# Gated linear attention, mLSTM, product-key expert and attention blocks on 256 tokens

A Trainium2 kernel in Tile, and a series of changes to it. Each change is traced through the code, then its result is given.

The kernel runs mixers, a product-key expert layer (`peer`) and two attention blocks; weights stream through `raw`, `wH` and `wL` slots as high and low halves that `mm3` multiplies on TensorE. In `peer`, `u_tile` fills `acts` with the scores of all experts, and the generator `extract` picks each token's scores into `act` with a one-hot matmul, in two steps for each of 64 blocks of four tokens. `weights` turns `act` into `Z`, GpSimd gathers the expert rows into `vrow` tiles, and matmuls accumulate them into four PSUM banks, one 32-partition quadrant for each group. When `extract` is finished the `acts` pools close, and `context` is traced in between the remaining blocks on the freed bytes. Tile orders all engines through the tiles they share and through the slots of each tag.

## The inputs

The reference program's inputs, by name, type and shape:

~~~text
x: float32 [1, 256, 1024]
c: float32 [1, 1024]
ctx: float32 [1, 256, 1024]
c_ctx: float32 [1024]
w_mod: float32 [1, 1024, 6144]
b_mod: float32 [1, 6144]
norm1_g: float32 [1, 1024]
w_in: float32 [1, 1024, 3632]
ml_conv_w: float32 [1, 3, 1024]
ml_gate_b: float32 [1, 16]
ml_norm_g: float32 [1, 512]
gla_lr_w2: float32 [1, 2, 16, 256]
gla_alpha_b: float32 [1, 2, 256]
gla_norm_g: float32 [1, 512]
w_out: float32 [1, 1024, 1024]
norm2_g: float32 [1, 1024]
peer_wq: float32 [1, 1024, 2048]
peer_keys: float32 [1, 8, 2, 128, 128]
peer_u: float32 [1, 16384, 1024]
peer_v: float32 [1, 16384, 1024]
norm_f_g: float32 [1024]
c_2: float32 [1, 1024]
ctx_2: float32 [1, 256, 1024]
c_ctx_2: float32 [1024]
norm_gain_2: float32 [2, 1024]
w_mod_2: float32 [2, 1024, 3072]
b_mod_2: float32 [2, 3072]
w_in_2: float32 [2, 1024, 2816]
att_q_gain_2: float32 [2, 64]
att_k_gain_2: float32 [2, 64]
pool_w_2: float32 [2, 4, 64, 64]
pool_scale_2: float32 [2, 256]
na_q_gain_2: float32 [2, 64]
na_k_gain_2: float32 [2, 64]
na_rpb_2: float32 [2, 4, 15, 31]
w_out_2: float32 [2, 1024, 1024]
~~~

## The kernel

This version passes the check below. Parts that the changes do not touch are left out, as marked.

~~~python
from contextlib import ExitStack
from itertools import islice
import numpy as np
import concourse.bass as bass
import concourse.tile as tile
from concourse import mybir
F32 = mybir.dt.float32
F32R = mybir.dt.float32r
BF16 = mybir.dt.bfloat16
I32 = mybir.dt.int32
U32 = mybir.dt.uint32
AF = mybir.ActivationFunctionType
ALU = mybir.AluOpType
AX = mybir.AxisListType
PSUM = bass.MemoryType.PSUM
EPS = 1e-6
P = 128
T = 256
D = 1024
NEG = -1e30
PAIRS = [(a, b) for a in range(16) for b in range(16 // (a + 1))]
NC = len(PAIRS)
def cand_runs():
    runs, col, a = [], 0, 0
    while a < 16:
        nb = 16 // (a + 1)
        n = 1
        while a + n < 16 and 16 // (a + n + 1) == nb:
            n += 1
        runs.append((col, a, n, nb))
        col += n * nb
        a += n
    return runs
class Builder:
    def __init__(self, tc, A, out, dbg=None, stop=None):
        self.tc, self.nc, self.A, self.out = tc, tc.nc, A, out
        self.dbg_t, self.stop, self.acc_tag = dbg or {}, stop, "acc"
        self.plan, self.ready1 = [], []
        self.pin = self.pin_in = lambda ins: ins
    def dbg(self, name, ap):
        if name in self.dbg_t:
            self.nc.gpsimd.dma_start(self.dbg_t[name], ap)
    def load(self, pool, shape, name, src=None, eng=None, dtype=F32, **kw):
        t = pool.tile(shape, dtype, name=name, **kw)
        (eng or self.nc.scalar).dma_start(t, self.A[name] if src is None else src)
        return t
    def rsqrt(self, pool, v, n, scale, tag, mul=1.0):
        nc = self.nc
        x, y = [pool.tile([P, n], F32, name=f"rs{i}_{tag}", tag=f"rs{i}_{tag}", bufs=2)
                for i in "xy"] if pool else (v, v)
        nc.vector.tensor_scalar(x, v, scale / mul ** 2, EPS / mul ** 2, op0=ALU.mult, op1=ALU.add)
        nc.gpsimd.tensor_tensor(y, x, self.half[:, :n], op=ALU.pow)
        return y
    def split(self, src, low=None):
        nc = self.nc
        raw = self.st.tile([P, 1024], F32, name="raw", tag="raw", bufs=self.nraw)
        self.pin_in(nc.sync.dma_start(raw, src))
        H = self.st.tile([P, 1024], F32R, name="wH", tag="wH", bufs=self.nsplit)
        L = self.st.tile([P, 1024], F32R, name="wL", tag="wL", bufs=self.nsplit)
        self.pin(nc.scalar.copy(H, raw))
        self.pin((low or nc.vector).tensor_sub(L, raw, H.bitcast(F32)))
        return H, L
    def piece(self, src, low=None):
        if self.ready1:
            r = self.ready1.pop(0)
        else:
            r = self.split(src, low)
        if self.plan and not self.ready1:
            self.ready1.append(self.split(self.plan.pop(0)))
        for g, n in self.side:
            for _ in range(n):
                next(g, None)
        return r
    def stream(self, nsplit, nraw):
        self.nsplit, self.nraw, self.side = nsplit, nraw, []
        p = self.tc.tile_pool(name="stream", bufs=1, reuse_waits="tile")
        return p
    def finish(self):
        gens = [g for g, _ in self.side]
        self.side = []
        while gens:
            for g in list(gens):
                try:
                    next(g)
                except StopIteration:
                    gens.remove(g)
    def mm3(self, ps, a, b, start, stop):
        mm = self.nc.tensor.matmul
        mm(ps, a[0], b[1], start=start, stop=False)
        mm(ps, a[0], b[0], start=False, stop=False)
        mm(ps, a[1], b[0], start=False, stop=stop)
    def acc(self, shape=(P, 512), name="acc"):
        return self.pp.tile(list(shape), F32, name=name, tag=self.acc_tag, bufs=4)
    def ps(self, shape=(P, 512), name="ps"):
        return self.pp.tile(list(shape), F32, name=name, tag="ps", bufs=4)
    def run(self, gen):
        while True:
            try:
                next(gen)
            except StopIteration as e:
                return e.value
# ... lines 102 to 121 left out
    def T_gen(self, src, h, spans, n=512):
        kk = 1024 // n
        out = [self.acc((P, c1 - c0)) for c0, c1 in spans]
        for j in range(8 // kk):
            H, L = self.piece(src[j])
# ... lines 127 to 134 left out
    def proj_tok(self, *a, **k):
        return self.run(self.tok_gen(*a, **k))
    def proj_T(self, *a, **k):
        return self.run(self.T_gen(*a, **k))
    def cond(self, name, n):
        nc = self.nc
        raw = self.load(self.cp, [P, 8, 2], name)
        c = self.cp.tile([P, 8, n], F32, name=name + "P", tag="condP", bufs=1)
        nc.gpsimd.memset(c, 0.0)
        self.silu2(c[:, :, 0:2], raw, raw)
        nc.vector.tensor_scalar(c[:, :, 0:2], c[:, :, 0:2], 0.5, None, op0=ALU.mult)
        return c
    def silu2(self, dst, src, x):
        self.nc.scalar.activation(dst, src, AF.Tanh, scale=0.5)
        self.nc.vector.scalar_tensor_tensor(dst, dst, 1.0, x, op0=ALU.add, op1=ALU.mult)
    def mod_raw(self, src):
        raw = self.mp.tile([P, 1024], F32, name="mraw", tag="mraw", bufs=self.nmraw)
        self.pin_in(self.nc.sync.dma_start(raw, src))
        return raw
    def mod_gen(self, cond, src, got):
# ... lines 155 to 166 left out
        m = self.mp.tile([P, 512], F32, name="modP", tag="modP", bufs=self.nmod)
# ... lines 168 to 170 left out
    def mod_pool(self, pool, nmod, nmraw):
        self.mp, self.nmod, self.nmraw = pool, nmod, nmraw
    def mod_cols(self, dst, m, bias):
        nc = self.nc
        n = dst.shape[2]
        ps = self.ps((P, 4, 2), name="mcps")
        for b in range(4):
            nc.tensor.matmul(ps[:, b], m[:, b * P:(b + 1) * P], self.sel2, start=True, stop=True)
        nc.vector.tensor_tensor(dst, ps[:, :, 0:n], bias[:, :, None].to_broadcast([P, 4, n]), op=ALU.add)
    def row(self, dst, cols):
        nc = self.nc
        d = self.mp.tile([P, 4, P], F32, name="modR", tag="mraw", bufs=self.nmraw)
# ... lines 183 to 188 left out
    def rms_unit(self, pool, x, xn=None, junk=None, ms=None):
        nc = self.nc
        if ms is not None:
            if xn is None:
                xn = pool.tile([P, 2, D], F32, name="nxn", tag="nxn", bufs=1)
            for tb in range(2):
                r = pool.tile([P, 1], F32, name="nr", tag="nr", bufs=2)
# ... lines 196 to 200 left out
        ss = pool.tile([P, 2], F32, name="nss", tag="nss", bufs=2)
        if xn is None:
            xn = pool.tile([P, 2, D], F32, name="nxn", tag="nxn", bufs=1)
# ... lines 204 to 220 left out
    def affine(self, pool, src, k, A, B, h, c0):
        nc = self.nc
        d0, d1 = h[0][:, k, c0:c0 + T], h[1][:, k, c0:c0 + T]
        hf = pool.tile([P, T], F32, name="nhf", tag="nhf", bufs=3)
        nc.scalar.activation(d0, src, AF.Identity, scale=A(k), bias=B(k))
        nc.vector.tensor_scalar(hf, src, A(k), B(k), op0=ALU.mult, op1=ALU.add)
        (nc.gpsimd if k % 2 else nc.vector).tensor_sub(d1, hf, d0.bitcast(F32))
    def norm_gen(self, pool, xn, A, B, h):
        for kp, ps in self.flips(xn):
            for kk in range(2):
                self.affine(pool, ps[:, kk], 2 * kp + kk, A, B, h, 0)
            yield
    def build(self):
        with ExitStack() as es:
            pool = lambda name, bufs=1, **kw: es.enter_context(self.tc.tile_pool(name=name, bufs=bufs, **kw))
# ... lines 236 to 248 left out
    def consts(self):
# ... lines 250 to 252 left out
        self.one = cp.tile([P, 1], F32, name="one")
# ... lines 254 to 256 left out
        self.ms = cp.tile([P, 2, 2], F32, name="ms")
        self.half = cp.tile([P, 16], F32, name="half")
        nc.gpsimd.memset(self.half, -0.5)
        self.bp, self.Kc = None, []
        self.mcols = [cp.tile([P, 2, 8, 2], F32, name=f"mc{l}") for l in range(2)]
    def mixers(self):
        nc, tc, A = self.nc, self.tc, self.A
        es = ExitStack()
        pool = lambda name, s=es, **kw: s.enter_context(tc.tile_pool(name=name, bufs=1, reuse_waits="tile", **kw))
        with es:
# ... lines 267 to 269 left out
            h = [hp.tile([P, 8, 512], F32R, name=f"hT{i}") for i in range(2)]
# ... lines 271 to 285 left out
            self.g1 = mo.tile([P, D], F32, name="g1row")
# ... lines 287 to 293 left out
            mixT = [tp.tile([P, 8, T], F32R, name=f"mixT{i}") for i in range(2)]
# ... lines 295 to 307 left out
    def add_out(self, pool, src, h, x, g, dst=None, low=None, late=None, ms=None):
        nc = self.nc
        def add(c, out):
            cs = slice(c * 512, (c + 1) * 512)
            for tb in range(2):
                t = pool.tile([P, 512], F32, name="aot", tag="gated", bufs=2)
# ... lines 314 to 326 left out
    def mod(self, c, dst):
        return self.mod_gen(self.cd, self.A["w_mod"][c],
                            lambda m: self.mod_cols(dst, m, self.bcol[:, 4 * c:4 * c + 4]))
    def front(self, h):
        nc, tc, A = self.nc, self.tc, self.A
        m1, m2 = (self.cp.tile([P, 2, 8, 2], F32, name=f"m{i}") for i in (1, 2))
        a1 = self.cp.tile([P, 8, 2], F32, name="a1")
        self.a2, self.m2 = self.cp.tile([P, 8], F32, name="a2"), m2
        with tc.tile_pool(name="np", bufs=1, side="right") as npool:
# ... lines 336 to 339 left out
            ctx = npool.tile([P, 2, D], F32, name="ctx")
            xT = npool.tile([P, 2, 8, T], F32, name="xT")
            n1g = self.load(self.cp, [P, 8], "norm1_g")
            def unit(i):
                two = lambda t: t.rearrange("p (a k) t -> p a (k t)", a=2)
                to, junk = (ctx, two(h[0][:, 0:4])) if i else (two(xT[:, 1]), None)
                for kp, ps in self.flips(self.rms_unit(npool, (self.x, ctx)[i], to, junk)):
                    (nc.scalar.copy if kp % 2 else nc.vector.tensor_copy)(xT[:, i, 2 * kp:2 * kp + 2], ps)
# ... lines 348 to 359 left out
            def go(g, n):
                for _ in range(n):
                    next(g, None)
# ... lines 363 to 378 left out
    def later(self):
# ... lines 380 to 387 left out
        g, self.g2c = [self.cp.tile([P, 8, 1], F32, name=f"g{j}c") for j in (1, 2)]
# ... lines 389 to 395 left out
    def w_in(self, mx, h, first):
        nc, A = self.nc, self.A
        L, LC = (0, T), (0, 512)
        four, two = [0, P, 2 * P, 3 * P], [0, P]
        if not first:
            o = self.proj_tok(A["w_gr"], h, two)
            self.gr = mx.tile([P, 2, 512], F32, name="gr")
# ... lines 403 to 406 left out
            self.mo = mx.tile([P, 2, 512], F32, name="mo")
# ... lines 408 to 411 left out
        self.gkT = mx.tile([P, 2, 512], F32, name="gkT")
        self.gqT = mx.tile([P, 2, T], F32, name="gqT")
# ... lines 414 to 418 left out
        self.xg = mx.tile([P, 512], F32, name="xg")
        nc.vector.tensor_scalar(self.xg, misc, gb, None, op0=ALU.add)
        o = self.proj_tok(A["w_gv"], h, four)
        self.gv = mx.tile([P, 4, 512], F32, name="gv")
# ... lines 423 to 425 left out
        self.kT = mx.tile([P, 4, 512], F32, name="kT")
        self.qT = mx.tile([P, 4, T], F32, name="qT")
        def conv(dst, ps, b, lat, ctx):
            w = lambda j: cw[:, b, j:j + 1]
            y = mx.tile([P, 512], F32, name="cvy", tag="cvy", bufs=2)
# ... lines 431 to 447 left out
        self.v1 = mx.tile([P, 4, 4, P + 1], F32, name="v1")
# ... lines 449 to 453 left out
    def head_norm(self, pool, src, gain, tag, mul, sq=("hsq", 1)):
        nc = self.nc
        sq = pool.tile([P, 4, P], F32, name="hsq", tag=sq[0], bufs=sq[1])
        nc.scalar.activation(sq, src, AF.Square)
        ss = pool.tile([P, 4], F32, name="hss", tag="hss", bufs=2)
# ... lines 459 to 463 left out
    def gla(self, gp):
# ... lines 465 to 469 left out
        reset = gp.tile([P, 513], F32, name="reset")
        nc.gpsimd.memset(reset, 1.0)
        nc.gpsimd.memset(reset[:, 0::64], 0.0)
        AT = [gp.tile([P, 2, 2, P], F32, name=f"gAT{hh}") for hh in range(2)]
# ... lines 474 to 480 left out
        for d in range(2):
            for blk in range(2):
                ps = self.ps(name="alps")
                nc.tensor.matmul(ps, lrw[:, d, blk * P:(blk + 1) * P], self.xg, start=True, stop=True)
                xa = gp.tile([P, 512], F32, name="xa", tag="xa", bufs=4)
                t = gp.tile([P, 512], F32, name="lst", tag="lst", bufs=4)
# ... lines 487 to 489 left out
        self.mls = self.mx.tile([64, 512], F32, name="mls")
# ... lines 491 to 502 left out
        for d in range(2):
            rev = (lambda a: a) if d == 0 else (lambda a: a[:, ::-1])
            rp, ep = (32, 63) if d == 0 else (31, 0)
            for blk in range(2):
# ... lines 507 to 513 left out
                dq = gp.tile([P, T], F32, name="dq", tag="dq", bufs=2)
                nc.vector.tensor_sub(f3(dq), b3[:, 0:4], c64(b3[:, 0:4, rp:rp + 1], 4))
                de = gp.tile([P, 512], F32, name="de", tag="xa", bufs=4)
                nc.vector.tensor_sub(f3(de), c64(b3[:, :, ep:ep + 1], 8), b3)
                ex = gp.tile([P, 3, T], F32, name="gex", tag="gex", bufs=2)
# ... lines 519 to 522 left out
                Dk = gp.tile([P, 8], F32, name="gD", tag="gD", bufs=2)
# ... lines 524 to 526 left out
                qt[d, blk] = gp.tile([P, T], F32, name=f"qt{d}{blk}")
                kt[d, blk] = gp.tile([P, T], F32, name=f"kt{d}{blk}")
                qs[d, blk] = gp.tile([P, T], F32, name=f"qs{d}{blk}")
# ... lines 530 to 539 left out
                ks = gp.tile([P, 4, P], F32, name="ks", tag="lst", bufs=4)
                nc.scalar.copy(ks, tp)
                S = gp.tile([P, 4, P], F32, name=f"SS{d}{blk}")
# ... lines 543 to 545 left out
                for i, c in enumerate(order[:7]):
# ... lines 547 to 554 left out
                    cur = S[:, nxt] if i >= 3 else gp.tile([P, P], F32, name="Srun", tag=f"Srun{d}{blk}", bufs=2)
# ... lines 556 to 563 left out
        self.glh = self.mx.tile([P, 2, 512], F32, name="glh")
# ... lines 565 to 593 left out
    def ml_scans(self, gp):
        nc = self.nc
        ls = self.mls
        ig = gp.tile([P, 512], F32, name="mlig", tag="lst", bufs=4)[0:64]
# ... lines 598 to 600 left out
        b = gp.tile([P, 512], F32, name="mlb", tag="lst", bufs=4)[0:64]
        r = ls
        one = gp.tile([64, 1], F32, name="mlone")
        nc.gpsimd.memset(one, 1.0)
        um = gp.tile([P, 512], F32, name="um", tag="lst", bufs=4)
# ... lines 606 to 622 left out
        umT = self.umT = self.mx.tile([P, 4, P], F32, name="umT")
        nc.vector.tensor_copy(umT, tp)
        en = self.mlen = self.mx.tile([P, 2, 64], F32, name="mlen")
        nc.scalar.activation(en, umT[:, 0:2, 64:], AF.Exp, scale=-1.0)
    def mlstm(self, lp):
# ... lines 628 to 631 left out
        hml = lp.tile([P, 2, 4, P], F32, name="hml")
        for h in range(4):
# ... lines 634 to 642 left out
            E = []
            for d in range(2):
                nc.tensor.matmul(rb[:, d], self.ident[0:64, 32 * d + h:32 * d + h + 1].to_broadcast([64, P]),
                                 r[:, 0:T], start=True, stop=True)
                e = lp.tile([P, 4, T], F32, name="mlE", tag="mlE", bufs=2)
# ... lines 648 to 666 left out
            for tb in range(2):
# ... lines 668 to 673 left out
                dn = lp.tile([P, 2, 1], F32, name="mldn", tag="mldn", bufs=3)
# ... lines 675 to 687 left out
    def topk(self, pool, tb, S, sel, at, far):
        nc = self.nc
        V, X = nc.vector, AX.X
        t_ = lambda shape, name, dt=F32, bufs=1: pool.tile(shape, dt, name=name, tag=name, bufs=bufs)
# ... lines 692 to 753 left out
    def peer(self):
        nc, tc, A = self.nc, self.tc, self.A
        R0 = 72
        with ExitStack() as es:
            pool = lambda name, s=es, **kw: s.enter_context(
                tc.tile_pool(name=name, bufs=1, reuse_waits="tile", **kw))
# ... lines 760 to 762 left out
            identb = pe.tile([P, P], BF16, name="identb")
            nc.vector.tensor_copy(identb, self.ident)
            sel = pe.tile([P, 2, T], F32, name="sel")
            at = pe.tile([P, T], U32, name="at")
            far = pe.tile([P, 2, P], BF16, name="far")
            hp = pool("h2")
            hv = lambda name, dt: hp.tile([P, 1024], dt, name=name, tag="hv", bufs=4)
            h2 = [[hv(f"h2T{i}{j}", F32R).rearrange("p (k t) -> p k t", t=T) for j in range(2)]
                  for i in range(2)]
            ea = ExitStack()
            acts = [pool("ATa", ea, side="right").tile([P, T, R0], F32, name="ATa")]
            with tc.tile_pool(name="np2", bufs=1, reuse_waits="tile") as npool:
# ... lines 775 to 780 left out
            def h2_gen(src, c0):
                out = [self.acc((P, T)) for _ in range(4)]
                for j in range(4):
                    H, L = self.piece(src[j])
                    for b, o in enumerate(out):
                        for k in range(2):
                            kg, s = 2 * j + k, k * 512 + b * P
# ... lines 788 to 790 left out
            def u_tile(i1):
                H, L = self.piece(A["u"][i1])
                ps = self.acc((P, T), name="ups")
                for k in range(8):
                    self.mm3(ps, (H[:, k * P:(k + 1) * P], L[:, k * P:(k + 1) * P]),
                             (h2[0][k // 4][:, k % 4], h2[1][k // 4][:, k % 4]), k == 0, k == 7)
                nc.scalar.copy(acts[0][:, :, i1] if i1 < R0 else acts[1][:, :, i1 - R0], ps)
            with ExitStack() as et:
                tk = pool("tk", et)
                S = [tk.tile([P, 16, P], F32, name=f"S{tb}") for tb in range(2)]
                with tc.tile_pool(name="qk", bufs=1, reuse_waits="tile") as qk:
                    keys = self.load(qk, [P, 16, P], "keys")
                    qT = qk.tile([P, 16, T], F32, name="pqT")
                    for c in range(4):
# ... lines 805 to 807 left out
                        for tb in range(2):
                            ps = self.ps((P, 4, P), name="scps")
                            for b in range(4):
                                nc.tensor.matmul(ps[:, b], qT[:, 4 * c + b, tb * P:(tb + 1) * P],
                                                 keys[:, 4 * c + b], start=True, stop=True)
                            nc.scalar.copy(S[tb][:, 4 * c:4 * c + 4], ps)
                gens = [self.topk(tk, tb, S[tb], sel, at, far) for tb in range(2)]
                def both():
                    for g in gens:
                        yield from g
                self.mod_pool(pool("tkm", et), 1, 4)
                it = both()
                for i1 in range(R0):
                    if i1 == 4:
                        self.pin_in = self.tc.keep_in_program_order
                        self.cd2 = self.cond("cond2", 32)
                        mods = self.mods2()
                    u_tile(i1)
                    for _ in range(1 + i1 % 2):
                        next(it, None)
                    if i1 >= 4:
                        next(mods, None)
                self.pin_in = lambda ins: ins
                self.run(it)
                self.run(mods)
            zp = pool("zv")
            eb = ExitStack()
            acts.append(pool("ATb", eb).tile([P, T, P - R0], F32, name="ATb"))
            for i1 in range(R0, P):
                u_tile(i1)
            toks = [(b // 32, [32 * g + b % 32 for g in range(4)]) for b in range(64)]
            act = zp.tile([P, T], F32, name="act")
            junk = zp.tile([P, P], F32, name="junk")
            rows = A["v"].rearrange("a b d -> (a b) d")
            def extract():
                for tb, ts in toks:
                    ps = self.ps((P, 4, P), name="farps")
                    for i, t in enumerate(ts):
                        nc.tensor.matmul(ps[:, i], identb[:, t:t + 1].to_broadcast([P, P]), far[:, tb],
                                         start=True, stop=True)
                    oh = zp.tile([P, 4, P], F32, name="oh", tag="oh", bufs=2)
                    nc.vector.tensor_scalar(oh, ps, place, None, op0=ALU.is_equal)
                    yield
                    pm = self.ps((P, 4, P), name="pmps")
                    for i, t in enumerate(ts):
                        for a, r0, r1 in ((acts[0], 0, R0), (acts[1], R0, P)):
                            nc.tensor.matmul(pm[:, i, r0:r1], oh[:, i], a[:, tb * P + t], start=True, stop=True)
                    for i, t in enumerate(ts):
                        c = tb * P + t
                        nc.vector.scalar_tensor_tensor(junk, self.iota, sel[:, 0, c:c + 1], pm[:, i],
                                                       op0=ALU.is_equal, op1=ALU.mult, accum_out=act[:, c:c + 1])
                    yield
            def weights(b0, n):
                tb, q = b0 // 32, b0 % 32
                v = lambda t: t.rearrange("p (g b) -> p b g", g=4)[:, q:q + n]
                ts = slice(tb * P, (tb + 1) * P)
                w = zp.tile([P, 4, 4], F32, name="w", tag="w", bufs=2)[:, :n]
                nc.scalar.activation(w, v(act[:, ts]), AF.Gelu)
                nc.vector.tensor_tensor(w, w, v(sel[:, 1, ts]), op=ALU.mult)
                m = zp.tile([P, 4, 32], F32, name="zm", tag="zm", bufs=1)[:, :n]
                nc.vector.tensor_tensor(m, self.iota[:, None, 0:32].to_broadcast([P, n, 32]),
                                        self.iota[:, q:q + n, None].to_broadcast([P, n, 32]), op=ALU.is_equal)
                Z = zp.tile([P, 4, 4, 32], F32, name="Z", tag="Z", bufs=2)[:, :n]
                nc.vector.tensor_tensor(Z, m[:, :, None, :].to_broadcast([P, n, 4, 32]),
                                        w[:, :, :, None].to_broadcast([P, n, 4, 32]), op=ALU.mult)
                return Z
            out = [self.acc(name="vacc") for _ in range(4)]
            self.acc_tag = "ps"
            ex, ctx = extract(), None
            chunks = [(0, 2), (2, 2)] + [(4 * i, 4) for i in range(1, 16)]
            done = 0
            e2 = ExitStack()
            for b0, n in chunks:
                while done < 2 * (b0 + n) and next(ex, True) is None:
                    done += 1
                Z = weights(b0, n)
                for b in range(b0, b0 + n):
                    tb, ts = toks[b]
                    V = []
                    for t in ts:
                        c = tb * P + t
                        v = (hv("vrow", F32) if ctx is None or t // 32 % 2 else
                             gx.tile([P, 1024], F32, name="vrow", tag="gx", bufs=4))
                        nc.gpsimd.indirect_dma_start(
                            v, None, rows, bass.IndirectOffsetOnAxis(ap=at[:, c:c + 1], axis=0))
                        V.append(v)
                    for dh in range(2):
                        for g, v in enumerate(V):
                            nc.tensor.matmul(out[2 * tb + dh][32 * g:32 * g + 32], Z[:, b - b0, g],
                                             v[:, dh * 512:(dh + 1) * 512], start=b % 32 == 0, stop=b % 32 == 31,
                                             tile_position=(0, 32 * g))
                    if ctx is None:
                        for _ in range(6):
                            if next(ex, True) is None:
                                done += 1
                        if done == 128:
                            next(ex, None)
                            eb.close()
                            ea.close()
                            gx = pool("gx", e2)
                            self.mod_pool(gx, 1, 1)
                            rows2 = self.rows2()
                            self.open2()
                            self.run(rows2)
                            ctx = self.context()
                    else:
                        for _ in range(3):
                            next(ctx, None)
            self.run(ctx)
            e2.close()
            return out
    def cols2(self, l):
        for c in range(4):
            yield from self.mod2(l, c, self.mcols[l][:, c // 2, c % 2 * 4:c % 2 * 4 + 4])
    def mod2(self, l, c, dst):
        return self.mod_gen(self.cd2, self.A["w_mod_2"][l, c],
                            lambda m: self.mod_cols(dst, m, self.bcol2[:, l, 4 * c:4 * c + 4]))
    def scale2(self, l):
        self.nc.vector.scalar_tensor_tensor(self.a[l], self.mcols[l][:, 1], 1.0,
                                            self.gain2[:, l, :, None].to_broadcast([P, 8, 2]),
                                            op0=ALU.add, op1=ALU.mult)
    def mods2(self):
        for l in range(2):
            yield from self.cols2(l)
        self.gc = [self.cp.tile([P, 8, n], F32, name=f"gc{j}") for j, n in enumerate((2, 1))]
        for c in range(2):
            for l in range(2):
                yield from self.mod2(l, 4 + c, self.gc[l][:, 4 * c:4 * c + 4])
    def rows2(self):
        gc = self.gc
        for c in range(2):
            b, d = slice(4 * c, 4 * c + 4), slice(512 * c, 512 * (c + 1))
            self.row(self.g2[c], self.g2c[:, b, 0])
            yield
            for g, cols in zip(self.gates[0] + self.gates[1], (gc[0][:, b, 0], gc[0][:, b, 1], gc[1][:, b, 0])):
                self.row(g[:, d], cols)
                yield
    def open2(self):
        nc = self.nc
        bp = self.bp = self.es2.enter_context(
            self.tc.tile_pool(name="b2", bufs=1, side="right", reuse_waits="tile"))
        self.g2 = [bp.tile([P, 512], F32, name="g2row", tag="gated", bufs=2) for _ in range(2)]
        self.gates = [[bp.tile([P, D], F32, name=f"gate{l}{i}") for i in range(2 - l)] for l in range(2)]
        self.gain2 = self.load(bp, [P, 2, 8], "norm_gain_2")
        self.rope = self.load(bp, [P, 2, 2, 64], "rope")
        self.a = [bp.tile([P, 8, 2], F32, name=f"b2a{l}") for l in range(2)]
        for l in range(2):
            self.scale2(l)
        return bp
    def pool2(self, es, name, side="left"):
        return es.enter_context(self.tc.tile_pool(name=name, bufs=1, side=side, reuse_waits="tile"))
    def first_norm(self, pool, out):
        nc, x = self.nc, self.x
        row = self.load(pool, [P, D], "normf", src=self.A["normf"].to_broadcast([P, D]))
        xn = pool.tile([P, 2, D], F32, name="fxn")
        ss = [pool.tile([P, 2], F32, name=f"fss{i}") for i in range(2)]
        for tb in range(2):
            for dh in range(2):
                d = slice(dh * 512, (dh + 1) * 512)
                t = pool.tile([P, 512], F32, name="vtmp", tag="vtmp", bufs=1)
                nc.vector.tensor_mul(t, out[2 * tb + dh], self.g2[dh])
                nc.vector.tensor_add(x[:, tb, d], x[:, tb, d], t)
            nc.scalar.activation(xn[:, tb], x[:, tb], AF.Square, accum_out=ss[0][:, tb:tb + 1])
# ... lines 971 to 973 left out
        t = pool.tile([P, 2], F32, name="fr")
# ... lines 975 to 978 left out
        nc.vector.tensor_scalar(xn[:, 0], x[:, 0], t[:, 0:1], None, op0=ALU.mult)
        nc.scalar.activation(xn[:, 1], x[:, 1], AF.Copy, scale=t[:, 1:2])
        return xn, r1
    def keys2(self, pool):
        k = [pool.tile([P, 2, T], F32R, name=f"k{i}") for i in range(2)]
        nk = [pool.tile([P, 4, T], F32R, name=f"nk{i}") for i in range(2)]
        return k, nk, pool.tile([P, 2, P], F32, name="av"), pool.tile([P, 2, T], F32, name="nv")
    def queries2(self, pool):
        qs, nqs = pool.tile([P, 8, T], F32R, name="qs"), pool.tile([P, 4, T], F32R, name="nqs")
        return (qs, nqs, pool.tile([P, 2, T], F32, name="bz"), pool.tile([P, 4, T], F32, name="ag"),
                pool.tile([P, 4, T], F32, name="bn"))
    def norm2(self, l, i, pool, xn, h):
        return self.norm_gen(pool, xn, lambda k: self.a[l][:, k, i:i + 1],
                             lambda k: self.mcols[l][:, 0, k, i:i + 1], h)
    def context(self):
        A, R = self.A, "right"
# ... lines 995 to 997 left out
        ctx = k0.tile([P, 2, D], F32, name="ctx_2")
        ms = k0.tile([P, 2, 2], F32, name="ctx_ms")
        load = lambda: self.nc.scalar.dma_start(ctx, A["ctx_2"])
        def norm(l, e, h):
            p = pool(e, "cn")
            self.rms_unit(p, ctx, ctx, h[1].rearrange("p (a k) t -> p a (k t)", a=2), ms if l else None)
            yield
            yield from self.norm2(l, 1, p, ctx, h)
        def parts(es, name):
            p = pool(es, name)
            return p, [p.tile([P, 8, T], F32R, name=f"{name}{i}") for i in range(2)]
        load()
        with ExitStack() as ec:
            cp, cat = parts(ec, "ccat")
            with ExitStack() as eq:
                Q = self.queries2(pool(eq, "cq"))
# ... lines 1014 to 1031 left out
    def block2(self, out):
        A = self.A
        for l in range(2):
            with ExitStack() as es:
# ... lines 1036 to 1038 left out
                h = [hp.tile([P, 8, T], F32R, name=f"xh{i}") for i in range(2)]
# ... lines 1040 to 1051 left out
                def attend():
                    et.close()
                    la, cp = self.pool2(es, "la"), self.pool2(es, "xcat")
                    cat.extend(cp.tile([P, 8, T], F32R, name=f"xcat{i}") for i in range(2))
                    return self.attend(l, "left", Q, [K, self.Kc[l]], cat, la)
# ... lines 1057 to 1060 left out
    def project(self, l, i, lt, h, K, Q, after=None):
        nc, A = self.nc, self.A
        W = A["w_in_2"][l]
# ... lines 1064 to 1071 left out
        if i == 0:
            tab = lt.tile([P, 2, 2, 2, 64], F32, name="tab")
# ... lines 1074 to 1076 left out
        def unit(out, *parts):
            ss = lt.tile([P, 16], F32, name="hss2", tag="hss2", bufs=2)
            R = [lt.tile([P, 512], F32, name="raw2", tag="raw2", bufs=4 - 2 * i) for _ in out]
# ... lines 1080 to 1095 left out
        def twice(nh):
            return lt.tile([P, nh * P], F32, name="kk", tag=f"kk{nh}", bufs=2 - i)
        def each(v, nh, to):
            if to is None:
                return v, v
            return v[:, :, None, :].to_broadcast([P, nh, 2, 64]), to.rearrange("p (h t d) -> p h t d", t=2, d=64)
        def rotate(v, nh, j, tb, to=None):
            v = v.rearrange("p (h d) -> p h d", d=64)
            t2 = lt.tile([P, 8, 64], F32, name="rot", tag="rot", bufs=2)[:, :nh]
# ... lines 1105 to 1112 left out
        def gain(v, nh, j, to=None):
            s, d = each(v.rearrange("p (h d) -> p h d", d=64), nh, to)
            g = gr[:, j:j + 1] if to is None else gr[:, j:j + 1, None]
            nc.vector.tensor_tensor(d, s, g.to_broadcast(list(d.shape)), op=ALU.mult)
        def place(v, nh, j, tb, to=None):
            if i == 0:
                rotate(v, nh, j, tb, to)
            else:
                gain(v, nh, j, to)
        LO, HI = slice(0, 64), slice(64, 128)
        def flip(v, nh):
            n = nh // 2
            ps = self.ps((P, n, P), name="fps")
            for j in range(n):
                nc.tensor.transpose(ps[:, j], v[:, j * P:(j + 1) * P], self.ident)
            return ps
        def put_q(v, nh, dst, c0):
            ps = flip(v, nh)
            for j, (own, far) in enumerate(((LO, HI), (HI, LO))):
                d = dst[:, j:nh:2, c0:c0 + P]
                nc.scalar.copy(d[own], ps[own])
                nc.vector.tensor_sub(d[far], ps[own], d[own].bitcast(F32))
        def put_k(v, nh, dst, c0):
            ps = flip(v, 2 * nh)
            d0, d1 = (x[:, :, c0:c0 + P] for x in dst)
            nc.scalar.copy(d0, ps)
            nc.vector.tensor_sub(d1, ps, d0.bitcast(F32))
        two = [0, P]
        def keys(out):
            for tb in range(2):
                nc.scalar.copy(av[:, tb], out[tb][:, P:T])
            R = yield from unit(out, (0, 2, 1.0), (T, 4, 1.0))
# ... lines 1145 to 1158 left out
        def na_values(out):
            for tb in range(2):
                (nc.scalar.copy if tb else nc.vector.tensor_copy)(nv[:, tb], out[tb])
            yield
        def queries(out):
            R = yield from unit(out, (0, 8, 0.125))
# ... lines 1165 to 1172 left out
        def na_queries(out):
            for tb in range(2):
                nc.scalar.copy(bz[:, tb], out[tb][:, T:])
            R = yield from unit(out, (0, 4, 0.125))
# ... lines 1177 to 1186 left out
        def gates(c, out):
            for b, o in enumerate(out):
                self.silu2((ag, bn)[c // 2][:, 2 * (c % 2) + b], o, o)
            yield
        def then(gen):
            if i:
                yield from gen
            else:
                self.side.append((gen, 1))
# ... lines 1196 to 1220 left out
    def attend(self, l, side, Q, Ks, cat, la=None):
# ... lines 1222 to 1225 left out
        def put(k, o, gate, scale=0.5):
            c = tmp.tile([P, 512], F32, name="gated", tag="gated", bufs=2)
            m = o.shape[1] * o.shape[2]
            c = c[:, :m].rearrange("p (a b) -> p a b", a=o.shape[1])
            nc.vector.scalar_tensor_tensor(c, o, scale, gate, op0=ALU.mult, op1=ALU.mult)
            d0, d1 = k(cat[0]), k(cat[1])
            nc.scalar.copy(d0, c)
            nc.gpsimd.tensor_sub(d1, c, d0.bitcast(F32))
# ... lines 1234 to 1240 left out
        def pool_out():
            py = self.ps((P, 2, T), name="poolps2")
            for g in range(4):
                r0 = 64 * (g % 2)
                nc.tensor.matmul(py[r0:r0 + 64, g // 2], pw[r0:r0 + 64, g // 2], bz[r0:r0 + 64, g // 2],
                                 start=True, stop=True, tile_position=(r0, r0))
            for b in range(2):
                put(lambda t: t[:, 4 + b:5 + b], py[:, b:b + 1], bn[:, b:b + 1], psc[:, b:b + 1])
        def scores(q, ks, bi):
# ... lines 1250 to 1256 left out
            st = tmp.tile([P, 3], F32, name="smst", tag="smst", bufs=4)
            nc.vector.tensor_reduce(st[:, 0:1], ps, axis=AX.X, op=ALU.max, negate=True)
            p = tmp.tile([P, n], F32, name="smp", tag="smp", bufs=3)
            nc.scalar.activation(p, ps, AF.Exp, bias=st[:, 0:1], accum_out=st[:, 1:2])
            return p, st
        def divide(p, st):
            nc.vector.reciprocal(st[:, 2:3], st[:, 1:2])
            nc.vector.tensor_scalar(p, p, st[:, 2:3], None, op0=ALU.mult)
        def turn(i, p, dst):
            tp = self.ps((P, nb, P), name="tps")
            for kb in range(nb):
                nc.tensor.transpose(tp[:, kb], p[:, kb * P:(kb + 1) * P], self.ident)
            (nc.scalar.copy if i % nb else nc.vector.tensor_copy)(dst, tp)
        def values(PT, v, o, m):
            for kb in range(nb):
                for j in range(2):
                    nc.tensor.matmul(o[64 * j:64 * j + 64], v(kb, j),
                                     PT[j][:, kb, :m].rearrange("p g t -> p (g t)"),
                                     start=(kb == 0), stop=(kb == nb - 1), tile_position=(0, 64 * j))
        def att_out(tb):
            c0 = tb * P
            o = self.ps((P, 4, P), name="pvo")
            values(PT, lambda kb, j: Ks[kb // 2][2][:, kb % 2, 64 * j:64 * j + 64],
                   o.rearrange("p g t -> p (g t)"), 4)
            put(lambda t: t[:, 0:4, c0:c0 + P], o, ag[:, :, c0:c0 + P])
        def na_out(hp, tb):
            o = self.ps((P, 1, P), name="nvo")
            ts = slice(tb * P, (tb + 1) * P)
            values(PT, lambda kb, j: Ks[kb // 2][3][:, kb % 2, (2 * hp + j) * 64:(2 * hp + j + 1) * 64],
                   o[:, 0], 1)
            put(lambda t: t[:, 6 + hp:7 + hp, ts], o, bn[:, 2 + hp:3 + hp, ts])
# ... lines 1288 to 1299 left out
        PT, S = [None, None], {}
        for t in range(len(todo) + 2):
            if t == 0:
                la = la or self.pool2(ea, "la", side)
                pw = self.load(la, [P, 2, 64], "pool_w", src=A["pool_w"][l])
                psc = self.load(la, [P, 2], "pool_s", src=A["pool_s"][l])
                nc.vector.tensor_scalar(psc, psc, 0.5, None, op0=ALU.mult)
                if nb == 4:
                    bias = self.load(la, [P, 2, 4, T], "na_bias", src=A["na_bias"][l])
            if t < len(todo):
                q, ks, bi, *_ = todo[t]
                S[t] = scores(q, ks, bi and bias and bias[:, bi[0], bi[1]])
            if 0 <= t - 1 < len(todo):
                divide(*S[t - 1])
            if t >= 2:
                *_, j, g, then = todo[t - 2]
                if g == 0:
                    PT[j] = la.tile([P, nb, 4, P], F32, name="PT", tag="PT", bufs=2)
# ... lines 1318 to 1324 left out
def _pieces(w, n=512):
    m, kk = w.shape[1] // n, 1024 // n
    a = w.reshape(8 // kk, kk, P, m, n).transpose(3, 0, 2, 1, 4)
    return np.ascontiguousarray(a.reshape(m, 8 // kk, P, 1024))
def _cols(v):
    return np.ascontiguousarray(v.reshape(8, P).T)
def lay(i):
    f = np.float32
    r = {}
    tok = lambda a: np.ascontiguousarray(a.reshape(2, P, D).transpose(1, 0, 2))
    r["ident"] = np.eye(P, dtype=f)
    s2 = np.zeros((P, 2), f)
    for g in range(4):
        for j in range(2):
            s2[32 * g + j, j] = 1
    r["sel2"] = s2
    r["x"], r["ctx"] = tok(i["x"]), tok(i["ctx"])
    two = lambda a, b: np.ascontiguousarray(np.stack([a.reshape(D), b.reshape(D)], -1).reshape(8, P, 2).transpose(1, 0, 2))
    r["cond"] = two(i["c"], i["c_ctx"])
    r["cond2"] = two(i["c_2"], i["c_ctx_2"])
    r["w_mod"] = _pieces(i["w_mod"][0])
    r["b_cols"] = np.ascontiguousarray(i["b_mod"].reshape(48, P).T)
    r["b_cols_2"] = np.ascontiguousarray(i["b_mod_2"].reshape(2, 24, P).transpose(2, 0, 1))
    r["norm1_g"], r["norm2_g"] = _cols(i["norm1_g"]), _cols(i["norm2_g"])
    w = i["w_in"][0]
# ... lines 1350 to 1361 left out
    for nm, c in (("w_mk", 512), ("w_mq", 0), ("w_gv", 2576), ("w_mv", 1024), ("w_mo", 1536), ("w_gr", 3088)):
        r[nm] = _pieces(w[:, c:c + 512])[0]
    r["conv_w"] = np.ascontiguousarray(i["ml_conv_w"][0].reshape(3, 8, P).transpose(2, 1, 0))
    r["alpha_b"] = np.ascontiguousarray(i["gla_alpha_b"][0].reshape(2, 2, P).transpose(2, 0, 1))
    r["gla_g"], r["ml_g"] = i["gla_norm_g"].reshape(1, 512), i["ml_norm_g"].reshape(1, 512)
    s, t = np.arange(P)[:, None], np.arange(P)[None, :]
    r["ml_mask"] = np.stack([(s <= t), (s >= t)], 1).astype(f)
    r["gla_mask"] = np.stack([(s <= t) & (s // 64 == t // 64), (s >= t) & (s // 64 == t // 64)], 1).astype(f)
    r["w_out"] = _pieces(i["w_out"][0])
    r["place"] = np.arange(P, dtype=f).reshape(P, 1)
    r["iota"] = np.arange(P, dtype=f).reshape(1, P)
    r["peer_wq"] = _pieces(i["peer_wq"][0])
    r["keys"] = np.ascontiguousarray(i["peer_keys"][0].reshape(16, P, P).transpose(2, 0, 1))
    r["u"] = np.ascontiguousarray(i["peer_u"][0].reshape(P, P, 8, P).transpose(0, 3, 2, 1)).reshape(P, P, 1024)
    r["v"] = i["peer_v"][0].reshape(P, P, 1024)
    r["normf"] = i["norm_f_g"].reshape(1, D)
    r["ctx_2"] = tok(i["ctx_2"])
    r["w_mod_2"] = np.stack([_pieces(w) for w in i["w_mod_2"]])
    r["norm_gain_2"] = np.ascontiguousarray(i["norm_gain_2"].reshape(2, 8, P).transpose(2, 0, 1))
    W = i["w_in_2"]
    off = dict(zip(("aq", "ak", "av", "ag", "bz", "bg", "nq", "nk", "nv", "ng"),
                   np.cumsum([0, 512, 128, 128, 512, 256, 256, 256, 256, 256])))
    col = lambda l, nm, n: W[l][:, off[nm]:off[nm] + n]
    perm = np.arange(512).reshape(2, 4, 64).transpose(1, 0, 2).reshape(-1)
    r["w_in_2"] = np.stack([_pieces(np.concatenate(
        [col(l, "ak", 128), col(l, "av", 128), col(l, "nk", 256), col(l, "aq", 512),
# ... lines 1388 to 1391 left out
    r["w_out_2"] = np.stack([_pieces(np.concatenate([w[:512][perm], w[512:]], 0)) for w in i["w_out_2"]])
    sw = np.arange(64).reshape(2, 2, 16)[:, ::-1].reshape(-1)
    qg, kg = i["att_q_gain_2"], i["att_k_gain_2"]
    r["gains"] = np.stack([qg, kg, i["na_q_gain_2"], i["na_k_gain_2"], qg[:, sw], kg[:, sw]], 1)
    t = np.arange(T)
    inv = (f(10000.0) ** (-np.arange(16, dtype=f) / f(16))).astype(f)
    tabs = np.zeros((T, 2, 64), f)
    for a, pos in enumerate((t // 64, t % 64)):
        ang = pos.astype(f)[:, None] * inv[None, :]
        c, sn = np.cos(ang), np.sin(ang)
        tabs[:, 0, 32 * a:32 * a + 32] = np.concatenate([c, c], 1)
        tabs[:, 1, 32 * a:32 * a + 32] = np.concatenate([-sn, sn], 1)
    r["rope"] = np.ascontiguousarray(tabs.reshape(2, P, 2, 64).transpose(1, 0, 2, 3))
    row, cl = t // 64, t % 64
    c0 = np.clip(cl - 8, 0, 48)
    dr = row[None, :] - row[:, None] + 7
    dc = cl[None, :] - cl[:, None] + 15
    inside = (cl[None, :] >= c0[:, None]) & (cl[None, :] < c0[:, None] + 16)
    rp = np.pad(i["na_rpb_2"].reshape(2, 4, 465), ((0, 0), (0, 0), (0, 1)), constant_values=NEG)
    at = np.where(inside, dr * 31 + dc, 465)
    r["na_bias"] = np.ascontiguousarray(rp[:, :, at].reshape(2, 4, 2, P, T).transpose(0, 3, 2, 1, 4))
    bd = np.zeros((4, T, T), f)
    for g, w in enumerate((2, 4, 8, 16)):
        lo, hi = np.maximum(t - w // 2, 0), np.minimum(t + w // 2 - 1, T - 1)
        for j in range(T):
            bd[g, lo[j]:hi[j] + 1, j] = f(1) / f(hi[j] - lo[j] + 1)
            bd[g, j, j] -= f(1)
    r["band"] = np.ascontiguousarray(bd.reshape(4, 2, P, T).transpose(2, 1, 0, 3))
    r["pool_w"] = np.ascontiguousarray(i["pool_w_2"].reshape(2, 2, 2, 64, 64).transpose(0, 2, 3, 1, 4)).reshape(2, P, 2, 64)
    r["pool_s"] = np.ascontiguousarray(i["pool_scale_2"].reshape(2, 2, P).transpose(0, 2, 1))
    return r
def kernel(**inputs):
    import concourse.bacc as _bacc
    from concourse.bass_utils import run_bass_kernel_spmd as _run
    arrs = lay({k: np.asarray(v) for k, v in inputs.items()})
    nc = _bacc.Bacc("TRN2", target_bir_lowering=False, num_devices=1)
    arrays, A = {}, {}
    for name, a in arrs.items():
        a = np.ascontiguousarray(a)
        arrays[f"in_{name}_dram"] = a
        A[name] = nc.dram_tensor(f"in_{name}_dram", a.shape, mybir.dt.from_np(a.dtype), kind="ExternalInput").ap()
    out = nc.dram_tensor("out_0_dram", (1, T, D), F32, kind="ExternalOutput").ap()
    with tile.TileContext(nc, schedule_with_timeline_sim=True) as tc:
        Builder(tc, A, out).build()
    r = _run(nc, [arrays], core_ids=[0])
    return r.results[0]["out_0_dram"]
~~~

## The check

Each version is built for the chip and then run in the instruction-level simulator with its race detector on. The run must end, and the outputs must be finite and agree with the reference within bounds. A version can fail by a data race (a PSUM bank conflict among them), a semaphore race, a deadlock, NaN or inf, wrong values, a read of memory that it has not written, or a refusal by the build. The simulator fills memory that was never written with NaN and refuses most reads of bytes that still belong to an earlier tile. Tile gives a tile its slot at its first write; tiles of one tag take their slots in the order in which the code first writes them, while other ready work may be reordered; a deadlock over slots is found when the kernel is built.

## Change 1, to the kernel above

~~~diff
--- before.py
+++ after.py
@@ -1,5 +1,5 @@
 from contextlib import ExitStack
-from itertools import islice
+from itertools import cycle, islice
 import numpy as np
 import concourse.bass as bass
 import concourse.tile as tile
@@ -874,6 +874,9 @@
             out = [self.acc(name="vacc") for _ in range(4)]
             self.acc_tag = "ps"
             ex, ctx = extract(), None
+            spare = lambda p, tag, n: lambda name, dt: p.tile([P, 1024], dt, name=name, tag=tag, bufs=n)
+            places = cycle([hv] * 4 + [spare(self.st, "raw", self.nraw)] * self.nraw +
+                           [spare(self.st, tag, self.nsplit) for tag in ("wH", "wL") for _ in range(self.nsplit)])
             chunks = [(0, 2), (2, 2)] + [(4 * i, 4) for i in range(1, 16)]
             done = 0
             e2 = ExitStack()
@@ -886,16 +889,16 @@
                     V = []
                     for t in ts:
                         c = tb * P + t
-                        v = (hv("vrow", F32) if ctx is None or t // 32 % 2 else
-                             gx.tile([P, 1024], F32, name="vrow", tag="gx", bufs=4))
+                        v = next(places)("vrow", F32)
                         nc.gpsimd.indirect_dma_start(
                             v, None, rows, bass.IndirectOffsetOnAxis(ap=at[:, c:c + 1], axis=0))
                         V.append(v)
                     for dh in range(2):
-                        for g, v in enumerate(V):
-                            nc.tensor.matmul(out[2 * tb + dh][32 * g:32 * g + 32], Z[:, b - b0, g],
-                                             v[:, dh * 512:(dh + 1) * 512], start=b % 32 == 0, stop=b % 32 == 31,
-                                             tile_position=(0, 32 * g))
+                        for g in (3, 2, 1, 0):
+                            tc.keep_in_program_order(nc.tensor.matmul(
+                                out[2 * tb + dh][32 * g:32 * g + 32], Z[:, b - b0, g],
+                                V[g][:, dh * 512:(dh + 1) * 512], start=b % 32 == 0, stop=b % 32 == 31,
+                                tile_position=(0, 32 * g)))
                     if ctx is None:
                         for _ in range(6):
                             if next(ex, True) is None:
@@ -905,6 +908,7 @@
                             eb.close()
                             ea.close()
                             gx = pool("gx", e2)
+                            places = cycle([hv] * 4 + [spare(gx, "gx", 5)] * 5)
                             self.mod_pool(gx, 1, 1)
                             rows2 = self.rows2()
                             self.open2()
~~~

The change rotates the `vrow` gathers through `hv`, then `raw`, `wH` and `wL`, later through `hv` and five `gx` slots, and issues the output matmuls from group 3 down to 0 in program order. Two things are to be checked: whether every borrowed `self.st` slot is free of live split pieces when a gather writes it, and whether the pinned matmuls release slots without a cyclic wait.

`places` lists `hv` four times, `raw` `self.nraw` times, and `wH` and `wL` `self.nsplit` times each. Every tag occurs as often as it has slots, so the four gathers of one block fit together. The split pieces in front of them were read by the `mm3` calls inside `u_tile`, all traced before the loop and waiting for nothing in it. Tile gives a gather its slot only after those reads, so no live piece is overwritten. Once `context` begins, `places` holds only `hv` and `gx`.

A pinned matmul of a block needs that block's `Z` and `V[g]` and, of the TensorE work, only what is traced ahead of it. A gather that waits for a slot waits for a split piece or `h2T` tile that `u_tile` read, or for a tile of an earlier block, whose matmuls, one per `dh`, stand earlier in the pinned order. Running 3 down to 0 only permutes reads of four tiles that are live together. `gx` opens after `done == 128` and `next(ex, None)`, when every read of `acts` has been traced. Each wait points back in the code, so no cycle forms.

Verdict: it passes the check.

Result: the version passed the check.

## Change 2, to the kernel above

~~~diff
--- before.py
+++ after.py
@@ -878,7 +878,7 @@
             done = 0
             e2 = ExitStack()
             for b0, n in chunks:
-                while done < 2 * (b0 + n) and next(ex, True) is None:
+                while done < b0 + n and next(ex, True) is None:
                     done += 1
                 Z = weights(b0, n)
                 for b in range(b0, b0 + n):
~~~

The change lowers the number of `extract` steps that must have run before each call of `weights` from `2 * (b0 + n)` to `b0 + n`. Two things are to be checked: whether every column of `act` that `weights` reads for a chunk has been written by then, and whether `done` still reaches 128 before `acts` is closed and `context` starts.

`extract` yields twice per block: after `oh`, and after the four `accum_out=act[:, c:c + 1]` writes. The columns of block b are therefore written in step 2b + 2. For the chunk `(0, 2)` the loop now stops at `done` = 2, when only block 0 is finished, which is columns 0, 32, 64 and 96.

`weights(0, 2)` then runs `nc.scalar.activation(w, v(act[:, ts]), AF.Gelu)` over columns 0, 1, 32, 33, 64, 65, 96 and 97. Columns 1, 33, 65 and 97 belong to block 1, whose writes are traced behind this read, so Tile makes the write wait for the read. `zv` opens after `et` has closed `tk`, and those columns still carry the bytes of an earlier tile when the Gelu reads them.

The second place holds. `done` is 2 + 6(b + 1) after block b: chunk `(2, 2)` finds 14, and block 20 gives exactly 128, so `acts` would close correctly. The read in the first chunk comes before that.

Verdict: it reads memory that it has not written, or goes out of bounds.

Result: the version read memory that it had not written, or went out of bounds.

~~~text
RuntimeError: Attempt to read data for sbuf tensor act_7850 (id: 922) accessed memory that's potentially conflicting with
  - S0_2466 (line 800, 
~~~

## Change 3, on top of change 1

~~~diff
--- before.py
+++ after.py
@@ -839,15 +839,19 @@
             act = zp.tile([P, T], F32, name="act")
             junk = zp.tile([P, P], F32, name="junk")
             rows = A["v"].rearrange("a b d -> (a b) d")
+            def onehot(tb, ts):
+                ps = self.ps((P, 4, P), name="farps")
+                for i, t in enumerate(ts):
+                    nc.tensor.matmul(ps[:, i], identb[:, t:t + 1].to_broadcast([P, P]), far[:, tb],
+                                     start=True, stop=True)
+                oh = zp.tile([P, 4, P], F32, name="oh", tag="oh", bufs=2)
+                nc.scalar.activation(oh, ps, AF.Abs, bias=place)
+                nc.scalar.activation(oh, oh, AF.Relu, bias=1.0, scale=-1.0)
+                return oh
             def extract():
-                for tb, ts in toks:
-                    ps = self.ps((P, 4, P), name="farps")
-                    for i, t in enumerate(ts):
-                        nc.tensor.matmul(ps[:, i], identb[:, t:t + 1].to_broadcast([P, P]), far[:, tb],
-                                         start=True, stop=True)
-                    oh = zp.tile([P, 4, P], F32, name="oh", tag="oh", bufs=2)
-                    nc.vector.tensor_scalar(oh, ps, place, None, op0=ALU.is_equal)
-                    yield
+                nxt = onehot(*toks[0])
+                for b, (tb, ts) in enumerate(toks):
+                    oh, nxt = nxt, onehot(*toks[b + 1]) if b < 63 else None
                     pm = self.ps((P, 4, P), name="pmps")
                     for i, t in enumerate(ts):
                         for a, r0, r1 in ((acts[0], 0, R0), (acts[1], R0, P)):
@@ -881,7 +885,7 @@
             done = 0
             e2 = ExitStack()
             for b0, n in chunks:
-                while done < 2 * (b0 + n) and next(ex, True) is None:
+                while done < b0 + n and next(ex, True) is None:
                     done += 1
                 Z = weights(b0, n)
                 for b in range(b0, b0 + n):
@@ -900,10 +904,10 @@
                                 V[g][:, dh * 512:(dh + 1) * 512], start=b % 32 == 0, stop=b % 32 == 31,
                                 tile_position=(0, 32 * g)))
                     if ctx is None:
-                        for _ in range(6):
+                        for _ in range(2):
                             if next(ex, True) is None:
                                 done += 1
-                        if done == 128:
+                        if done == 64:
                             next(ex, None)
                             eb.close()
                             ea.close()
@@ -1372,7 +1376,7 @@
     r["ml_mask"] = np.stack([(s <= t), (s >= t)], 1).astype(f)
     r["gla_mask"] = np.stack([(s <= t) & (s // 64 == t // 64), (s >= t) & (s // 64 == t // 64)], 1).astype(f)
     r["w_out"] = _pieces(i["w_out"][0])
-    r["place"] = np.arange(P, dtype=f).reshape(P, 1)
+    r["place"] = -np.arange(P, dtype=f).reshape(P, 1)
     r["iota"] = np.arange(P, dtype=f).reshape(1, P)
     r["peer_wq"] = _pieces(i["peer_wq"][0])
     r["keys"] = np.ascontiguousarray(i["peer_keys"][0].reshape(16, P, P).transpose(2, 0, 1))
~~~

The change builds each one-hot a block ahead with two activations on a negated `place`, makes `extract` yield once per block, and halves or thirds its step counts. Two things are to be checked: whether `onehot` yields exactly one and zero for every `far` value and no other reader needs the old `place`, and whether `done` counts whole blocks at `weights` and when `acts` closes.

`farps` is a bf16 matmul of one identity column with `far`, so each value is one product with 1 and stays exact. The Trainium skill's page "ScalarE: Activation LUTs" gives an activation as func(scale * in + bias) with one rounding. With `place` equal to -p the first writes |far - p|, an integer, and the second writes max(0, 1 - |far - p|): 1 at p = far and 0 elsewhere. The `is_equal` line, the one printed reader of the old `place`, is replaced. Two `oh` slots hold `oh` and `nxt`; the tile after them is written behind the matmuls that read `oh`.

`extract` now yields 64 times, each after a block's `act` writes, so `done` counts finished blocks and `done < b0 + n` covers every column that `weights` reads. The first chunk starts at 2 and each output block adds two, giving 64 after block 30. `next(ex, None)` then ends the generator, since `b < 63` stops the look-ahead. All 64 blocks have read `acts` before `eb.close()`.

Verdict: it passes the check.

Result: the version passed the check.

## Change 4, on top of change 1

~~~diff
--- before.py
+++ after.py
@@ -900,10 +900,10 @@
                                 V[g][:, dh * 512:(dh + 1) * 512], start=b % 32 == 0, stop=b % 32 == 31,
                                 tile_position=(0, 32 * g)))
                     if ctx is None:
-                        for _ in range(6):
+                        for _ in range(2):
                             if next(ex, True) is None:
                                 done += 1
-                        if done == 128:
+                        if done == 64:
                             next(ex, None)
                             eb.close()
                             ea.close()
~~~

The change advances `extract` two steps instead of six per output block and closes `eb` and `ea` when `done` is 64 instead of 128. Two things are to be checked: whether `extract` has made its last read of `acts` when those pools close, and whether the `act` columns of each chunk are written before `weights` reads them.

`extract` still yields twice for each of 64 blocks, and block k reads `acts` in step 2k + 2. `done` is 16 at chunk `(4, 4)` and rises by two per block, so it is 64 after block 27. `next(ex, None)` makes step 65, the `oh` of block 32, and the pools close with blocks 32 to 63 yet to read `acts`.

For chunk `(32, 4)` the `while` loop still traces eight steps ahead of `weights`, so code order is right there. But Tile releases `acts` only after block 63's reads, and `gx` and `b2` lie on its bytes. `rows2` writes there and waits. Block 28's pinned matmuls, traced behind it, wait too, so its four gathers keep all four `hv` slots, and block 30's second gather finds none.

Block 32's `pmps` is a `ps` tile, first written behind those of `rows2` and `context`. So `act` for blocks 32 to 35 stays unwritten, the single `zm` slot of that chunk is never freed for the next, and `acts` is never released. The circle is closed.

Verdict: it deadlocks.

Result: the version deadlocked.

~~~text
DeadlockException: Deadlock detected!
Tile zm_9996 (needed by I-9997, InstTensorTensor from kernel.py::868) is waiting for a slot of tag 'zm' (without tag= or offset=, a tile's tag is its name) of pool 'zv' (bufs=1); all of that tag's slots are held by zm_9701.
Tile vrow_9496 (needed by I-9499, InstDMACopy from kernel.py::893) is waiting for a slot of tag 'hv' of pool 'h2' (bufs=4); all of that tag's slots are held by vrow_9323, vrow_9327, vrow_9331, vrow_9335.
Tile raw_9868 (needed by I-9869, InstDMACopy from kernel.py::57) is waiting for a slot of tag 'raw' (without tag= or offset=, a tile's tag is its name) of pool 'stream' (bufs=3); all of that tag's slots are held by raw_9552, raw_9808, raw_9826.
[cut]
~~~

## Change 5, on top of change 1

~~~diff
--- before.py
+++ after.py
@@ -894,11 +894,10 @@
                             v, None, rows, bass.IndirectOffsetOnAxis(ap=at[:, c:c + 1], axis=0))
                         V.append(v)
                     for dh in range(2):
-                        for g in (3, 2, 1, 0):
-                            tc.keep_in_program_order(nc.tensor.matmul(
-                                out[2 * tb + dh][32 * g:32 * g + 32], Z[:, b - b0, g],
-                                V[g][:, dh * 512:(dh + 1) * 512], start=b % 32 == 0, stop=b % 32 == 31,
-                                tile_position=(0, 32 * g)))
+                        for g, v in enumerate(V):
+                            nc.tensor.matmul(out[2 * tb + dh][32 * g:32 * g + 32], Z[:, b - b0, g],
+                                             v[:, dh * 512:(dh + 1) * 512], start=b % 32 == 0, stop=b % 32 == 31,
+                                             tile_position=(0, 32 * g))
                     if ctx is None:
                         for _ in range(6):
                             if next(ex, True) is None:
~~~

The change returns the output matmuls to ascending group order and drops `tc.keep_in_program_order`, while the gathers keep rotating through `places`. Two things are to be checked: whether every `vrow` slot in `hv`, `raw`, `wH`, `wL` and `gx` is released without a cyclic wait under any allowed matmul order, and whether each `out` quadrant's `start` matmul stays ahead of its later accumulations.

`places` lists each tag as often as it has slots: `hv` four, `raw` `self.nraw`, `wH` and `wL` `self.nsplit` each, later `hv` four and `gx` five. The four gathers of one block therefore fit together, and a gather that waits for a slot waits for a tile that `u_tile` read before the loop, in `gx` for the reads of `acts`, all traced before `gx` opens, or for a tile of an earlier block. The latter is freed by its two matmuls, one per `dh`, which need their own gather, their `Z` and earlier sums in `out`, but no later gather. First writes within a tag keep code order, so whichever ready matmul goes first, every wait points back in the code and no cycle forms.

`start=b % 32 == 0` is set in blocks 0 and 32, traced ahead of the other 31 blocks of the same `tb`. All 32 write the same slice of `out[2 * tb + dh]`, and Tile keeps writes to the same bytes in traced order. Groups may interleave: the Trainium skill's page "PSUM — Partial Sum Buffer" limits the clearing by `first_mm` to the quadrants written, and each group owns one.

Verdict: it passes the check.

Result: the version passed the check.

## Change 6, to the kernel above

~~~diff
--- before.py
+++ after.py
@@ -1368,7 +1368,7 @@
     r["ml_mask"] = np.stack([(s <= t), (s >= t)], 1).astype(f)
     r["gla_mask"] = np.stack([(s <= t) & (s // 64 == t // 64), (s >= t) & (s // 64 == t // 64)], 1).astype(f)
     r["w_out"] = _pieces(i["w_out"][0])
-    r["place"] = np.arange(P, dtype=f).reshape(P, 1)
+    r["place"] = -np.arange(P, dtype=f).reshape(P, 1)
     r["iota"] = np.arange(P, dtype=f).reshape(1, P)
     r["peer_wq"] = _pieces(i["peer_wq"][0])
     r["keys"] = np.ascontiguousarray(i["peer_keys"][0].reshape(16, P, P).transpose(2, 0, 1))
~~~

The change negates the `place` input that `lay` prepares on the host and leaves the kernel's instructions as they are. Two things are to be checked: whether the `is_equal` comparison of `farps` with `place` still sets the right row of `oh` for every token, and whether `pm` then selects the `acts` values that `act` must hold.

`farps` broadcasts `far` of one token to all 128 partitions, and `nc.vector.tensor_scalar(oh, ps, place, None, op0=ALU.is_equal)` compares it with the partition's own `place`. `far` holds row numbers from 0 to 127, as the passing kernel's comparison with the old `place` shows, and the change does not touch it. `place` now holds 0, -1, down to -127. The only value common to both is 0, on partition 0. A candidate with `far` = 0 still gets its one; for any other row the column of `oh` is zero on all 128 partitions.

`pm` is `oh` transposed times the token's slice of `acts`, so a zero column gives a zero row of `pm`. The `scalar_tensor_tensor` with `accum_out=act[:, c:c + 1]` then sums zeros, and `act` is 0 in place of the expert's score. `weights` takes Gelu of 0, which is 0, so `w` and `Z` are 0 and the gathered row adds nothing to `out`. Everything stays finite and ordered, but nearly every expert contribution is lost before `first_norm` adds `out` to `x`.

Verdict: it gives wrong values.

Result: the version gave wrong values.

~~~text
output 0 (1, 256, 1024): relative error 2.586e-01 (under 2e-2 is asked for); farthest at (0, 128, 997): -519.6567993164062 for -247.6053466796875
~~~

## Change 7, to the kernel above

~~~diff
--- before.py
+++ after.py
@@ -892,15 +892,16 @@
                             v, None, rows, bass.IndirectOffsetOnAxis(ap=at[:, c:c + 1], axis=0))
                         V.append(v)
                     for dh in range(2):
-                        for g, v in enumerate(V):
-                            nc.tensor.matmul(out[2 * tb + dh][32 * g:32 * g + 32], Z[:, b - b0, g],
-                                             v[:, dh * 512:(dh + 1) * 512], start=b % 32 == 0, stop=b % 32 == 31,
-                                             tile_position=(0, 32 * g))
+                        for g in (3, 2, 1, 0):
+                            tc.keep_in_program_order(nc.tensor.matmul(
+                                out[2 * tb + dh][32 * g:32 * g + 32], Z[:, b - b0, g],
+                                V[g][:, dh * 512:(dh + 1) * 512], start=b % 32 == 0, stop=b % 32 == 31,
+                                tile_position=(0, 32 * g)))
                     if ctx is None:
-                        for _ in range(6):
+                        for _ in range(2):
                             if next(ex, True) is None:
                                 done += 1
-                        if done == 128:
+                        if done == 64:
                             next(ex, None)
                             eb.close()
                             ea.close()
~~~

The change issues the output matmuls from group 3 down to 0 in program order, advances `extract` two steps per output block, and closes `eb` and `ea` at `done == 64`. Two things are to be checked: whether the pinned matmuls and the `hv` and `gx` slots impose no cyclic wait, and whether no step of `extract` that reads `acts` remains once those pools close.

After block 27 `ctx` is set, so `if ctx is None or t // 32 % 2` puts `V[1]` and `V[3]` in `hv` and `V[0]` and `V[2]` in `gx`, which lies on bytes that `eb.close()` gave back. Block 28's second pinned matmul reads `V[2]`, so it and all pinned after it wait for the release of `acts`. Blocks 28 and 29 then hold the four `hv` slots, and block 30's `V[1]` waits.

`extract` yields twice for each of 64 blocks. `done` is 16 at chunk `(4, 4)`, rises by two per block and is 64 after block 27, with blocks 32 to 63 yet to read `acts`. Chunk `(32, 4)` resumes them, and Tile releases `acts` after the last.

`out` keeps the four `acc` slots and `self.acc_tag = "ps"` sends other sums to `ps`, so block 32's `pmps` is first written behind the `ps` tiles of `rows2` and `context`, whose data lie on the bytes of `acts`. `act` for blocks 32 to 35 stays unwritten, the one `zm` slot stays taken, and `acts` is never released: a closed circle.

Verdict: it deadlocks.

Result: the version deadlocked.

~~~text
DeadlockException: Deadlock detected!
Tile wH_9554 (needed by I-9556, InstTensorCopy from kernel.py::60) is waiting for a slot of tag 'wH' (without tag= or offset=, a tile's tag is its name) of pool 'stream' (bufs=3); all of that tag's slots are held by wH_9476, wH_9518, wH_9536.
Tile raw_9868 (needed by I-9869, InstDMACopy from kernel.py::57) is waiting for a slot of tag 'raw' (without tag= or offset=, a tile's tag is its name) of pool 'stream' (bufs=3); all of that tag's slots are held by raw_9552, raw_9808, raw_9826.
Tile zm_9996 (needed by I-9997, InstTensorTensor from kernel.py::868) is waiting for a slot of tag 'zm' (without tag= or offset=, a tile's tag is its name) of pool 'zv' (bufs=1); all of that tag's slots are held by zm_9701.
[cut]
~~~
